# A change to a kernel

A Trainium2 kernel in raw Bass. Each change is traced through the code before it is run; then its result is given, and at the end why.

## The inputs

From the reference program:

~~~python
D_MODEL = 1024
BATCH = 1
SEQ = 1024
DEPTH = 1
DEC_BATCH = 8
DEC_SEQ = 8
PAST_LEN = 2048
PAGE_SIZE = 128
MLA_HEADS = 8
MLA_NOPE = 64
ROPE_DIM = 32
MLA_V = 64
Q_RANK = 256
KV_RANK = 128
RW_HEADS = 8
RW_HEAD_DIM = 64
RW_DIM = RW_HEADS * RW_HEAD_DIM
D_WLORA = 64
D_ALORA = 64
D_GLORA = 128
RW_COLS = 3 * RW_DIM + D_WLORA + D_ALORA + D_GLORA
D_MIX = MLA_HEADS * MLA_V + RW_DIM
IN_COLS = Q_RANK + KV_RANK + ROPE_DIM + RW_COLS
D_FF = 2816
ROPE_BASE = 10000.0
Q_BLOCK = 128
SM_SCALE = (MLA_NOPE + ROPE_DIM) ** -0.5
ALPHA = (2 * DEPTH) ** 0.25
BETA = (8 * DEPTH) ** -0.25
NEG = -1e30
LN_EPS = 1e-5
RMS_EPS = 1e-6
GN_EPS = 64e-5
kernel_name = 'hybrid_mla_rwkv7_macaron_deepnorm_step'
~~~

The reference program's inputs, by name, type and shape:

~~~text
x_prompt: float32 [1, 1024, 1024]
x_sample: float32 [8, 8, 1024]
cache_ckv: float32 [1, 160, 128, 128]
cache_krope: float32 [1, 160, 128, 32]
state_wkv: float32 [1, 8, 8, 64, 64]
state_shift: float32 [1, 8, 1792]
page_table: int32 [8, 16]
ln1_g: float32 [1, 1024]
ln1_b: float32 [1, 1024]
ffa_w_gate: float32 [1, 1024, 2816]
ffa_w_up: float32 [1, 1024, 2816]
ffa_w_down: float32 [1, 2816, 1024]
w_in: float32 [1, 1024, 2208]
q_norm_g: float32 [1, 256]
w_uq: float32 [1, 256, 8, 96]
kv_norm_g: float32 [1, 128]
w_uk: float32 [1, 128, 8, 64]
w_uv: float32 [1, 128, 8, 64]
shift_mu: float32 [1, 1792]
w0: float32 [1, 512]
w_lora_up: float32 [1, 64, 512]
a0: float32 [1, 512]
a_lora_up: float32 [1, 64, 512]
g_lora_up: float32 [1, 128, 512]
k_k: float32 [1, 512]
k_a: float32 [1, 512]
r_k: float32 [1, 8, 64]
lnx_g: float32 [1, 512]
lnx_b: float32 [1, 512]
w_out: float32 [1, 1024, 1024]
ln2_g: float32 [1, 1024]
ln2_b: float32 [1, 1024]
ffb_w_gate: float32 [1, 1024, 2816]
ffb_w_up: float32 [1, 1024, 2816]
ffb_w_down: float32 [1, 2816, 1024]
ln3_g: float32 [1, 1024]
ln3_b: float32 [1, 1024]
~~~

## The kernel

This version passes the check below. Parts that the changes do not touch are left out, as marked.

~~~python
import numpy as np
import concourse.bass as bass
from concourse import mybir
from contextlib import ExitStack
F32 = mybir.dt.float32
F32R = mybir.dt.float32r
I32 = mybir.dt.int32
ACT = mybir.ActivationFunctionType
ALU = mybir.AluOpType
AX = mybir.AxisListType
ds = bass.ds
D = 1024
P = 128
KD = D // P
# ... lines 15 to 19 left out
NT = NTP + 1
# ... lines 21 to 32 left out
def rows_of(t):
    return P if t < NTP else TS
# ... lines 35 to 40 left out
    def at(self, value):
        return value + self.base
# ... lines 43 to 47 left out
    def at(self, value):
        return self.sem.at(self.n + value)
class Chain:
    def __init__(self, sem):
        self.h, self.base, self.n, self.off = sem.h, sem.base, 0, 0
    def next(self):
        self.n += 1
        return self.off + self.n + self.base
# ... lines 56 to 63 left out
class LnSems:
    def __init__(self, nc, ctx):
# ... lines 66 to 68 left out
        self.scaled, self.gained, self.norm_made, self.gb_in = (sem(n) for n in ("scaled", "gained", "norm_made", "gb_in"))
        self.res_in = [sem(f"res_in{u}") for u in range(2)]
        self.stored = [sem(f"stored{u}") for u in range(ZS)]
class RowNorm:
    def __init__(self, nc, S, N, tiles, x_src, dst, g_dram, b_dram, bufs, half_sum):
        self.nc, self.S, self.N, self.tiles, self.x_src, self.dst = nc, S, N, tiles, x_src, dst
        self.g_dram, self.b_dram, self.half_sum = g_dram, b_dram, half_sum
        self.xt, self.zt, self.stats, self.mv, self.std, self.gb, self.bb = bufs
    def z(self, n):
        return self.zt[n % ZS][:rows_of(self.tiles[n]), :]
    def load_gains(self, sp):
        N = self.N
        sp.dma_start(self.gb, self.g_dram.to_broadcast([P, D])).then_inc(N.gb_in.h, 16)
        sp.dma_start(self.bb, self.b_dram.to_broadcast([P, D])).then_inc(N.gb_in.h, 16)
    def load_rows(self, sp, n):
        t, N = self.tiles[n], self.N
        if n >= 2:
            sp.wait_ge(N.z_made.h, N.z_made.at(2 * (n - 1)))
        sp.dma_start(self.xt[:rows_of(t), n % 2, :], self.x_src(t)).then_inc(N.res_in[n % 2].h, 16)
# ... lines 88 to 93 stand in the diff
        eng.wait_ge(q.h, q.at(16 * (n // ZS + 1)))
    def root(self, act, n):
        r, s, N = rows_of(self.tiles[n]), n % 2, self.N
        act.wait_ge(N.var_made.h, N.var_made.at(n + 1))
        self.nc.scalar.activation(self.std[:r, s, 0:1], self.mv[:r, s, 1:2], ACT.Sqrt, bias=self.S.ln_eps[:r, :]).then_inc(N.std_made.h, 1)
    def scale(self, act, n):
        r, s, z, N = rows_of(self.tiles[n]), n % 2, self.z(n), self.N
        act.wait_ge(N.scale_made.h, N.scale_made.at(n + 1))
        self.nc.scalar.activation(z, z, ACT.Identity, bias=self.std[:r, s, 1:2], scale=self.std[:r, s, 0:1]).then_inc(N.scaled.h, 1)
    def half(self, dve, chain, n, c):
        r, s, N = rows_of(self.tiles[n]), n % 2, self.N
        z, x, cols = self.z(n), self.xt[:r, s, :], slice(c * 512, (c + 1) * 512)
        if c == 0:
# ... lines 107 to 109 left out
            if n >= 2:
                dve.wait_ge(N.scaled.h, N.scaled.at(n - 1))
# ... lines 112 to 114 left out
        dve.wait_ge(chain.h, chain.next())
    def variance(self, dve, n):
        r, s, N = rows_of(self.tiles[n]), n % 2, self.N
        self.nc.vector.bn_aggr(self.mv[:r, s, :], self.stats[:r, s].rearrange("p a b -> p (a b)")).then_inc(N.var_made.h, 1)
    def inverse(self, dve, chain, n):
        r, s, N, std = rows_of(self.tiles[n]), n % 2, self.N, self.std
        dve.wait_ge(N.std_made.h, N.std_made.at(n + 1))
        self.nc.vector.reciprocal(std[:r, s, 0:1], std[:r, s, 0:1]).then_inc(chain.h, 1)
        dve.wait_ge(chain.h, chain.next())
        dve.wait_ge(N.var_made.h, N.var_made.at(n + 1))
        self.nc.vector.scalar_tensor_tensor(std[:r, s, 1:2], self.mv[:r, s, 0:1], -1.0, std[:r, s, 0:1], ALU.mult, ALU.mult).then_inc(
            N.scale_made.h, 1)
    def gain(self, dve, n):
        r, N = rows_of(self.tiles[n]), self.N
        z = self.z(n)[:, 0:D // 2]
        if n == 0:
            dve.wait_ge(N.gb_in.h, N.gb_in.at(32))
        dve.wait_ge(N.scaled.h, N.scaled.at(n + 1))
        self.nc.vector.tensor_tensor(z, z, self.gb[:r, 0:D // 2], ALU.mult).then_inc(N.gained.h, 1)
    def right(self, pool, chain, n):
        r, z, N = rows_of(self.tiles[n]), self.z(n), self.N
        if n == 0:
            pool.wait_ge(N.gb_in.h, N.gb_in.at(32))
        pool.wait_ge(N.scaled.h, N.scaled.at(n + 1))
        self.nc.gpsimd.tensor_tensor(z[:, D // 2:], z[:, D // 2:], self.gb[:r, D // 2:], ALU.mult).then_inc(chain.h, 1)
# ... lines 140 to 145 stand in the diff
PIECES = (((0, 512),), ((0, 288), (288, 288)))
HALF, LEFT, RIGHT = 544, 256, 288
NE = NF // 2
UNITS = 2 * NE
UP = 7 * UNITS
DSLOTS = 7 * NE
WSLOTS = DSLOTS + NE
SLOTS = UP + WSLOTS
# ... lines 154 to 157 left out
X_ORDER = (4, 0, 5, 1, 6, 2, 7, 3, 8)
# ... lines 159 to 165 left out
class FfnSems:
    def __init__(self, nc, ctx):
# ... lines 168 to 174 left out
        self.xraw_made, self.xs_made, self.xlo_made, self.slo_made = (sem(n) for n in ("xraw_made", "xs_made", "xlo_made", "slo_made"))
        self.t_made, self.w_hi, self.w_split, self.slot_done, self.o_done = (sem(n) for n in ("t_made", "w_hi", "w_split", "slot_done",
# ... lines 177 to 182 left out
        self.tok_hi, self.tok_lo, self.tok_done = Later(self.xhi_made, 3 * 5), Later(self.xlo_made, 3 * 5), Later(self.x_turned, NT)
# ... lines 184 to 187 left out
        self.scale_made, self.scaled, self.left_made, self.right_made = (sem(n) for n in ("scale_made", "scaled", "left_made",
                                                                                          "right_made"))
    def close(self):
        for s, n in ((self.x_turned, NT + 3), (self.xhi_made, 3 * 5 + 2), (self.shi_made, 4 * 5 + 4 * NE), (self.xraw_made, 5 + 4),
                     (self.xs_made, 4 * 5 + 4 * NE), (self.xlo_made, 3 * 5 + 2), (self.slo_made, 4 * 5 + 12), (self.t_made, 4 * UNITS + NT),
                     (self.w_hi, SLOTS), (self.w_split, SLOTS), (self.slot_done, UP + DSLOTS - LAST), (self.o_done, 4),
# ... lines 194 to 196 left out
                     (self.z_made, len(TAKEN)), (self.var_made, NT), (self.std_made, NT), (self.scale_made, NT), (self.scaled, NT),
# ... lines 198 to 212 left out
class FfnEnd:
    def __init__(self, Q, by_tile, row_scale, row_sum, row_norm, rows_right, store_rows):
        self.Q = Q
# ... lines 216 to 219 left out
    def split(self, eng):
        eng.wait_ge(self.Q.w_split.h, self.Q.w_split.at(SLOTS))
# ... lines 222 to 234 left out
def ffn(nc, S, blk, tag, x_src, wg, wu, wd, g_dram, b_dram, dst, scratch, before, last_stage):
    Q = S.ffn
# ... lines 237 to 239 left out
    with ExitStack() as ctx:
# ... lines 241 to 243 left out
        TB = sb("T", [P, 4 * 512])
# ... lines 245 to 270 left out
        ps = ctx.enter_context(nc.psum_tensor(f"ps_{tag}", [P, 8, 512], F32))
        T = TB[:].rearrange("p (j c) -> p j c", j=4)
        gb, bb = TB[:, :D], TB[:, D:2 * D]
# ... lines 274 to 366 left out
        def by_tile(pe, a):
            if a == 0:
                pe.wait_ge(Q.w_split.h, Q.w_split.at(SLOTS))
# ... lines 370 to 377 left out
        def scale(act, p):
            r, z = rows_of(ROWS[p]), z_of(ROWS[p])[:, edge(p):]
            act.wait_ge(Q.scale_made.h, Q.scale_made.at(p + 1))
            nc.scalar.activation(z, z, ACT.Identity, bias=std[:r, p % XS, 1:2], scale=std[:r, p % XS, 0:1]).then_inc(Q.scaled.h, 1)
# ... lines 382 to 385 left out
        def take(dve, name, a):
# ... lines 387 to 409 left out
            V.tensor_tensor(out, src, bank, ALU.add).then_inc(Q.z_made.h, 1)
        def half_stats(dve, chain, p, dh):
# ... lines 412 to 420 left out
            V.bn_stats(stats[:rows_of(t), p % XS, dh, :], z_half(t, dh)).then_inc(chain.h, 1)
            dve.wait_ge(chain.h, chain.next())
# ... lines 423 to 425 left out
        def inverse(dve, chain, p):
            r, s = rows_of(ROWS[p]), p % XS
            dve.wait_ge(Q.std_made.h, Q.std_made.at(p + 1))
            V.reciprocal(std[:r, s, 0:1], std[:r, s, 0:1]).then_inc(chain.h, 1)
            dve.wait_ge(chain.h, chain.next())
            dve.wait_ge(Q.var_made.h, Q.var_made.at(p + 1))
            V.scalar_tensor_tensor(std[:r, s, 1:2], mv[:r, s, 0:1], -1.0, std[:r, s, 0:1], ALU.mult, ALU.mult).then_inc(
                Q.scale_made.h, 1)
        def centred(dve, p):
# ... lines 435 to 438 left out
            V.scalar_tensor_tensor(z, z, mv[:r, s, 0:1], gb[:r, :edge(p)], ALU.subtract, ALU.mult).then_inc(Q.centred.h, 1)
        def left(dve, p):
# ... lines 441 to 443 left out
            V.scalar_tensor_tensor(z, z, std[:r, s, 0:1], bb[:r, :edge(p)], ALU.mult, ALU.add).then_inc(Q.left_made.h, 1)
# ... lines 445 to 453 left out
        def right(pool, chain, p):
            r, z = rows_of(ROWS[p]), z_of(ROWS[p])[:, edge(p):]
            pool.wait_ge(Q.scaled.h, Q.scaled.at(p + 1))
            nc.gpsimd.tensor_tensor(z, z, gb[:r, edge(p):], ALU.mult).then_inc(chain.h, 1)
            pool.wait_ge(chain.h, chain.next())
            nc.gpsimd.tensor_tensor(z, z, bb[:r, edge(p):], ALU.add).then_inc(Q.right_made.h, 1)
# ... lines 460 to 463 left out
        def _(sp):
            def load_x(k):
# ... lines 466 to 470 left out
                sp.dma_start(xin(k % 4)[:rows_of(t)], x_src(t)).then_inc(Q.x_in[k % 4].h, 16)
            def load_w(l):
                if l >= WB:
                    m = l - WB
                    last = 7 * (m // 2) + 6 if m < 2 * UNITS else UP + 2 * (m - 2 * UNITS) + 2
                    sp.wait_ge(Q.w_split.h, Q.w_split.at(last))
                out, arrived = wraw[:, l % WB, :], Q.w_in[l % WB].h
                if l < 2 * UNITS:
                    u, g = divmod(l, 2)
                    src, out = up[u % 2][:, :, u // 2 + g * NE, :], out.rearrange("p (k c) -> p k c", c=P)
                    sp.dma_start(out, src).then_inc(arrived, 16)
                elif l < 2 * UNITS + NE:
                    sp.dma_start(out.rearrange("p (a c) -> p a c", a=2), down[:, :, l - 2 * UNITS, :]).then_inc(arrived, 16)
                else:
                    for a in range(2):
                        i, j = divmod(2 * (l - 2 * UNITS - NE) + a + NE, NE)
                        src = {1: t_dram[3, j], 2: down[:, 0, NE + j, :], 3: down[:, 1, NE + j, :], 4: t_dram[0, j], 5: t_dram[1, j],
                               6: t_dram[2, j]}[i]
                        if i in (1, 4, 5, 6):
                            sp.wait_ge(Q.d_out.h, Q.d_out.at(16 * NE))
                        sp.dma_start(out[:, a * 512:(a + 1) * 512], src).then_inc(arrived, 16)
# ... lines 492 to 563 left out
            for s in range(DSLOTS):
# ... lines 565 to 574 left out
                if s == 22:
                    sp.wait_ge(Q.w_split.h, Q.w_split.at(UP))
                    sp.dma_start(gb, g_dram.to_broadcast([P, D])).then_inc(Q.gb_in.h, 16)
                    sp.dma_start(bb, b_dram.to_broadcast([P, D])).then_inc(Q.gb_in.h, 16)
# ... lines 579 to 587 left out
        def _(pe):
            def turn(k):
# ... lines 590 to 592 left out
                if before is None and j in (2, 3):
                    pe.wait_ge(Q.xlo_made.h, Q.xlo_made.at(3 * (j - 2) + (1 if k % 2 == 0 else 3)))
                if before is not None and j in (1, 2):
                    pe.wait_ge(Q.xlo_made.h, Q.xlo_made.at(3 * (j - 1) + (1 if k % 2 == 0 else 3)))
                if q == 0:
                    pe.wait_ge(Q.xlo_made.h, Q.xlo_made.at(3 * 3))
# ... lines 599 to 606 left out
            def up_slot(u, i):
                n = 7 * u + i
                if u == 0 and i in (0, 2):
                    pe.wait_ge(Q.xlo_made.h, Q.xlo_made.at(12 + {0: 2, 2: 3}[i]))
                elif u == 0 and i != 6:
                    if i == 1:
                        pe.wait_ge(Q.xlo_made.h, Q.xlo_made.at(15))
# ... lines 614 to 631 left out
                pe.wait_ge(Q.w_split.h, Q.w_split.at(n + 1))
# ... lines 633 to 680 left out
            def down_slot(i, j):
                pe.wait_ge(Q.w_split.h, Q.w_split.at(weights_of(i, j) + (2 if i == 0 else 1)))
# ... lines 683 to 688 left out
                        down_bank_free(i, a)
                    last = down_part(pe, i, j, a)
                if tokens and j < NE - 1:
                    last = token_part(i, j)
                last.then_inc(Q.product_done.h, 1)
            pe.wait_ge(S.const_ready.h, S.const_ready.at(1))
            if before is not None:
# ... lines 696 to 703 stand in the diff
            for i in range(7):
                for j in range(NE if i < 6 else NE - LAST):
                    down_slot(i, j)
            if last_stage:
                for a in range(4):
                    by_tile(pe, a)
        @blk.scalar
        def _(act):
            def copy(out, src):
                return nc.scalar.activation(out, src, ACT.Copy)
            def x_parts(j, first=None, second=None):
                q = ITEMS[j]
                a11, a12, a21, a22 = quadrants(q)
                act.wait_ge(Q.x_turned.h, Q.x_turned.at(min(2 * j + 1, NT)))
                if before is None and j in (2, 3):
                    act.wait_ge(Q.slo_made.h, Q.slo_made.at(4 * (j - 1)))
                if before is not None and j in (1, 2):
                    act.wait_ge(Q.slo_made.h, Q.slo_made.at(4 * j))
                if before is not None:
                    before.item(act, j)
                copy(sums(q, 2), a21).then_inc(Q.xraw_made.h, 1)
                for i, src in ((6, a22), (0, a11), (2, a12)):
                    if i == 0:
                        act.wait_ge(Q.x_turned.h, Q.x_turned.at(min(2 * j + 2, NT)))
                    copy(item_of(q, i, 0), src).then_inc(Q.xhi_made.h, 1)
# ... lines 729 to 735 stand in the diff
            def fill(n):
                wait_source(act, n)
                if n >= WC:
                    wait_weight_slot(act, n - WC)
                if before is not None and n in (WC - 2, WC - 1):
                    act.wait_ge(Q.slo_made.h, Q.slo_made.at(4 * 4))
                copy(W[:, n % WC, 0, :], source(n)).then_inc(Q.w_hi.h, 1)
# ... lines 743 to 873 left out
        def _(dve):
            chain = Chain(S.dve_chain)
            def x_parts(j, first=None, second=None):
                q = ITEMS[j]
                a11, a12, _, a22 = quadrants(q)
                made = Q.xs_made
                def low_part(i, src):
                    V.tensor_tensor(item_of(q, i, 1), src, item_of(q, i, 0).bitcast(F32), ALU.subtract).then_inc(Q.xlo_made.h, 1)
                dve.wait_ge(Q.xraw_made.h, Q.xraw_made.at(j + 1))
                dve.wait_ge(Q.xhi_made.h, Q.xhi_made.at(3 * j + (1 if q else 3)))
                V.tensor_tensor(sums(q, 0), sums(q, 2), a22, ALU.add).then_inc(made.h, 1)
                low_part(6, a22)
                if first is not None:
                    first()
                dve.wait_ge(made.h, made.at(4 * j + 1))
# ... lines 889 to 897 stand in the diff
                low_part(2, a12)
            def weight_sum(u, j):
                if j == 0 and u == 0:
                    dve.wait_ge(Q.slo_made.h, Q.slo_made.at(12))
                elif j == 0:
                    dve.wait_ge(Q.w_split.h, Q.w_split.at(7 * u))
                for g in range(2):
                    l = 2 * u + g
# ... lines 906 to 912 left out
            def fill(n):
# ... lines 914 to 920 left out
                V.tensor_tensor(W[:, n % WC, 1, :], source(n), W[:, n % WC, 0, :].bitcast(F32), ALU.subtract).then_inc(Q.w_split.h, 1)
            def add_first(u, j):
                dve.wait_ge(Q.snap_made.h, Q.snap_made.at(3 * u + j + 1))
                V.tensor_tensor(snap[:, j, :], snap[:, j, :], snap[:, 0, :], ALU.add).then_inc(chain.h, 1)
                dve.wait_ge(chain.h, chain.next())
            def combine(u, j):
# ... lines 927 to 936 left out
                V.tensor_tensor(out, part, pair_bank(bank), ALU.add).then_inc(made.h, 1)
# ... lines 938 to 946 left out
            def hidden_sums(e, part):
# ... lines 948 to 950 left out
                if part == 0:
                    dve.wait_ge(Q.h_made.h, Q.h_made.at(4 * e + 4))
                    V.tensor_tensor(s1, q[1], q[3], ALU.add).then_inc(Q.hs_made.h, 1)
# ... lines 954 to 966 left out
            def token_sum(name, dh, bank):
# ... lines 968 to 973 left out
                V.tensor_tensor(z, z, low[:TS, dh, :], ALU.add).then_inc(chain.h, 1)
                dve.wait_ge(chain.h, chain.next())
                V.tensor_tensor(z, z, ps[:TS, bank, :], ALU.add).then_inc(Q.z_made.h, 1)
# ... lines 977 to 1059 left out
        def _(pool):
# ... lines 1061 to 1068 left out
            def add_sum(t, dh, a):
                z = z_half(t, dh)
                G_.tensor_tensor(z, z, usum[:, a, :], ALU.add).then_inc(Q.added.h, 1)
            def sums_low(n, parts):
                q = ITEMS[n]
                for m in parts:
                    j = (3, 1, 4, 5)[m]
                    pool.wait_ge(Q.shi_made.h, Q.shi_made.at(4 * n + m + 1))
                    G_.tensor_tensor(item_of(q, j, 1), sums(q, m), item_of(q, j, 0).bitcast(F32), ALU.subtract).then_inc(Q.slo_made.h, 1)
# ... lines 1078 to 1137 left out
def in_projection(nc, S, blk, before, x_src, w_in, A, rope_tab, prep, pend, bon, lat, shift_out, ckv_out, krope_out, sems, late, first):
# ... lines 1139 to 1141 left out
    with ExitStack() as ctx:
# ... lines 1143 to 1175 left out
        ps = ctx.enter_context(nc.psum_tensor("ps_pj", [P, 8, 512], F32))
        x_in, w_arrived = [sem(f"x_in{u}") for u in range(XN)], [sem(f"w_in{u}") for u in range(WR)]
        x_turned, xhi_made, xlo_made = sem("x_turned"), sem("xhi_made"), sem("xlo_made")
        w_hi, w_split, step_done, c_done = sem("w_hi"), sem("w_split"), sem("step_done"), sem("c_done")
# ... lines 1180 to 1235 left out
        def _(sp):
            def load_x(n):
# ... lines 1238 to 1240 left out
                sp.dma_start(xin[:rows_of(n), n % XN, :], x_src(n)).then_inc(x_in[n % XN].h, 16)
            def load_w(s):
                if s >= 2 * NSEQ:
                    return
                if s >= WR:
                    sp.wait_ge(w_split.h, w_split.at(s - WR + 1))
                c = SEQ[s % NSEQ]
                if isinstance(c, tuple):
                    src = wM[:, 2 * c[1]:2 * c[1] + 2, :]
                    dst = wraw[:, s % WR, :2 * MLA_COLS].rearrange("p (k c) -> p k c", k=2)
                else:
                    src, dst = wT[:, :, c, :], wraw[:, s % WR, :].rearrange("p (k c) -> p k c", c=P)
                sp.dma_start(dst, src).then_inc(w_arrived[s % WR].h, 16)
# ... lines 1254 to 1281 left out
        def _(pe):
            def turn(n):
                pe.wait_ge(x_in[n % XN].h, x_in[n % XN].at(16 * (n // XN + 1)))
                if n in (2, 3):
                    pe.wait_ge(xlo_made.h, xlo_made.at(n - 1))
                if n in (4, 5):
                    pe.wait_ge(t1_made.h, t1_made.at(RWS))
                if n >= 6:
                    pe.wait_ge(xlo_made.h, xlo_made.at(n - 1))
# ... lines 1291 to 1294 left out
            def m_step(b, j):
                s = b * NSEQ + j
                pe.wait_ge(w_split.h, w_split.at(s + 1))
# ... lines 1298 to 1310 left out
            def c_step(b, i):
                s, r = b * NSEQ + i, rw_step(b, i)
                pe.wait_ge(w_split.h, w_split.at(s + 1))
# ... lines 1314 to 1367 left out
            for b in range(2):
# ... lines 1369 to 1382 left out
                pe.wait_ge(xlo_made.h, xlo_made.at(4 + 5 * b))
# ... lines 1384 to 1565 left out
        def _(dve):
            chain = Chain(S.dve_chain)
            V = nc.vector
            def x_lo(n):
                dve.wait_ge(xhi_made.h, xhi_made.at(n + 1))
                c = x_cols(n)
                V.tensor_tensor(xlo[:, :, c], turn_view(n), xhi[:, :, c].bitcast(F32), ALU.subtract).then_inc(xlo_made.h, 1)
# ... lines 1573 to 1579 left out
            def squares(b):
                for n, t in enumerate(BLOCKS[b]):
                    r = rows_of(t)
                    dve.wait_ge(c32_made.h, c32_made.at(t + 1))
                    for h, (o, w) in enumerate(((0, QR), (QR, KVR))):
# ... lines 1585 to 1589 left out
                        else:
                            last.then_inc(chain.h, 1)
                            dve.wait_ge(chain.h, chain.next())
            def inverse_roots(b):
# ... lines 1594 to 1596 left out
                dve.wait_ge(chain.h, chain.next())
            def normed(t):
# ... lines 1599 to 1607 left out
                V.tensor_tensor(nrm[:r, s, QR + KVR:], rot[:r, s, 0, :], rot[:r, s, 1, :], ALU.add).then_inc(nrm_made.h, 1)
# ... lines 1609 to 1635 left out
            def decays(b, p):
# ... lines 1637 to 1640 left out
                V.tensor_tensor_scan(cs[:, :n], scan_mask[:, :n], sig[:, p, :n], 0.0, ALU.mult, ALU.add).then_inc(chain.h, 1)
                dve.wait_ge(chain.h, chain.next())
# ... lines 1643 to 1647 left out
                dve.wait_ge(chain.h, chain.next())
                V.tensor_tensor(dm[:, :n], dd[:, :n], sig[:, p, :n], ALU.subtract).then_inc(dm_made.h, 1)
            def keys(b, p):
# ... lines 1651 to 1656 left out
                dve.wait_ge(chain.h, chain.next())
# ... lines 1658 to 1681 left out
            def finish(b, p):
# ... lines 1683 to 1685 left out
                dve.wait_ge(chain.h, chain.next())
# ... lines 1687 to 1691 left out
                dve.wait_ge(chain.h, chain.next())
# ... lines 1693 to 1708 left out
            V.tensor_scalar(omu[:], mu[:], -1.0, 1.0, ALU.mult, ALU.add).then_inc(omu_made.h, 1)
            V.tensor_scalar(oka[:], vecs[:, 3, :], -1.0, 1.0, ALU.mult, ALU.add).then_inc(omu_made.h, 1)
# ... lines 1711 to 1872 left out
            return ctx.enter_context(nc.sbuf_tensor(f"{name}_pi", shape, F32, side="right"))
# ... lines 1874 to 1898 left out
def mla_prompt(nc, S, blk, lat, A, y_mla, inputs, sems, before, late, first):
    QD = HD + ROPE
    used = first.used
    with ExitStack() as ctx:
# ... lines 1903 to 1913 left out
        ps = ctx.enter_context(nc.psum_tensor("ps_mp", [P, 8, 512], F32))
# ... lines 1915 to 1921 left out
        def heads(eng, body, before=None):
# ... lines 1923 to 2073 left out
        def _(dve):
# ... lines 2075 to 2081 left out
            def maxima(h, i):
# ... lines 2083 to 2085 left out
                nc.vector.tensor_tensor(diag, diag, causal[:], ALU.add).then_inc(chain.h, 1)
# ... lines 2087 to 2184 left out
def mla_sample(nc, S, blk, lat, I, y_mla, sems, before, finished, used, group0):
    QD = HD + ROPE
    M = H * NQ
    with ExitStack() as ctx:
# ... lines 2189 to 2202 left out
        ps = ctx.enter_context(nc.psum_tensor("ps_ms", [P, 8, 512], F32))
# ... lines 2204 to 2400 left out
        def _(dve):
# ... lines 2402 to 2405 left out
            def maxima(p):
# ... lines 2407 to 2412 left out
                V.tensor_tensor(new, new, causal8[:], ALU.add).then_inc(chain.h, 1)
                dve.wait_ge(chain.h, chain.next())
# ... lines 2415 to 2417 left out
                dve.wait_ge(chain.h, chain.next())
                V.reduce_max(m[:, u, :], mx[:, u, :], AX.X).then_inc(chain.h, 1)
                dve.wait_ge(chain.h, chain.next())
# ... lines 2421 to 2429 left out
            dve.wait_ge(chain.h, chain.next())
            V.tensor_tensor(rot[:, :, hi], q[:, :, lo], table(1, hi), ALU.mult).then_inc(chain.h, 1)
            dve.wait_ge(chain.h, chain.next())
            V.tensor_tensor(q, q, table(0, slice(0, ROPE)), ALU.mult).then_inc(chain.h, 1)
            dve.wait_ge(chain.h, chain.next())
            V.tensor_tensor(q, q, rot[:], ALU.add).then_inc(q_roped.h, 1)
# ... lines 2436 to 2438 left out
            for p in range(NPR):
# ... lines 2440 to 2443 left out
                dve.wait_ge(chain.h, chain.next())
                V.reciprocal(rl[:, u, :], rl[:, u, :]).then_inc(chain.h, 1)
                dve.wait_ge(chain.h, chain.next())
# ... lines 2447 to 2488 left out
            return ctx.enter_context(nc.sbuf_tensor(f"{name}_fg", shape, F32, side="right"))
# ... lines 2490 to 2496 left out
def rwkv(nc, S, blk, prep, pend, bon, state_wkv, A, y_rw, states_out, sems, before, finished, group0):
    NP = NTP
    W = 2 * CH
    with ExitStack() as ctx:
# ... lines 2501 to 2514 left out
        IF, Q = sb("IF", [P, H, W]), sb("Q", [P, H, W])
# ... lines 2516 to 2520 left out
        ps = ctx.enter_context(nc.psum_tensor("ps_rk", [P, 8, 512], F32))
# ... lines 2522 to 2535 left out
        var_made, root_made, inv_made, scaled = sem("var_made"), sem("root_made"), sem("inv_made"), sem("scaled")
# ... lines 2537 to 2571 left out
        def scale(act, g):
# ... lines 2573 to 2576 left out
            last.then_inc(scaled.h, 1)
        def variances(dve, chain, g):
# ... lines 2579 to 2584 left out
            dve.wait_ge(chain.h, chain.next())
# ... lines 2586 to 2588 left out
        def inverses(dve, chain, g):
            dve.wait_ge(root_made.h, root_made.at(g + 1))
            nc.vector.reciprocal(hsd[:, 0, :], hsd[:, 0, :]).then_inc(chain.h, 1)
            dve.wait_ge(chain.h, chain.next())
# ... lines 2593 to 2616 left out
        def _(pe):
# ... lines 2618 to 2716 left out
            def inverse(g):
                pe.wait_ge(f_made.h, f_made.at(g + 1))
                for h in range(H):
                    for k in range(2):
                        last = diag(ps[:, 4, h * W:(h + 1) * W], GD[:, h, 1], IF[:, h], k)
                last.then_inc(q_done.h, 1)
# ... lines 2723 to 2915 left out
        def _(act):
# ... lines 2917 to 2961 left out
            def inverse(g):
                act.wait_ge(q_done.h, q_done.at(g + 1))
                if g >= 1:
                    act.wait_ge(p_done.h, p_done.at(g))
                copy(Q[:].rearrange("p h c -> p (h c)"), ps[:, 4, :], ACT.Copy).then_inc(q_made.h, 1)
# ... lines 2967 to 3016 left out
        def _(dve):
# ... lines 3018 to 3039 left out
            def x_parts(g):
                dve.wait_ge(x_done.h, x_done.at(g + 1))
                if g >= 2:
                    dve.wait_ge(h_done.h, h_done.at(g - 1))
                V.tensor_tensor(X[:, g % 2], by_head(6).rearrange("p h (a c) -> p h a c", a=2), masks_of(3, 2), ALU.mult).then_inc(
                    x_made.h, 1)
            def power4(g):
# ... lines 3047 to 3050 left out
                V.tensor_tensor(M4[:, :, 0:2, :], by_head(6).rearrange("p h (a c) -> p h a c", a=2), L[:, :, 1:3, :], ALU.add).then_inc(
                    p4_made.h, 1)
            def power8(g):
                dve.wait_ge(p8_done.h, p8_done.at(g + 1))
                dve.wait_ge(p4_made.h, p4_made.at(g + 1))
                if not prompt(g):
                    dve.wait_ge(p_done.h, p_done.at(g))
                    V.tensor_tensor(Q[:], by_head(6)[:, :, :W], M4[:, :, 1, :], ALU.add).then_inc(p8_made.h, 1)
# ... lines 3059 to 3061 left out
                V.tensor_tensor(GI[:], by_head(6).rearrange("p h (a c) -> p h a c", a=2), M4[:, :, 1:3, :], ALU.add).then_inc(p8_made.h, 1)
            def corner(g):
# ... lines 3064 to 3066 left out
                V.tensor_tensor(IF[:], ps[:, 5, :].rearrange("p (h c) -> p h c", h=H), mask[:, 5:6, :].to_broadcast([P, H, W]),
                                ALU.add).then_inc(f_made.h, 1)
            def keys(g):
# ... lines 3070 to 3075 left out
                V.tensor_tensor(HR[:, g % 2].rearrange("p h (s t) -> p h s t", s=2), ends_of(by_head(4)), ends_of(KK[:, g % 2]),
                                ALU.add).then_inc(h_made.h, 1)
            def transitions(g, hf):
# ... lines 3079 to 3082 left out
                V.tensor_tensor(T[:, 2 * hf:2 * hf + 2].rearrange("p c q v -> p (c q) v"), by_head(2)[:, :, CH:96], one, ALU.add).then_inc(
                    t_made.h, 1)
            def reads(g, hf):
# ... lines 3086 to 3088 left out
                R = pairs_in(g)[:, :, 0, :]
# ... lines 3090 to 3165 left out
        def _(pool):
# ... lines 3167 to 3172 left out
            def start_sums(g):
# ... lines 3174 to 3176 left out
                V.tensor_tensor(L[:, :, 2, :], X[:, g % 2, :, 0, :], mask[:, 5:6, :].to_broadcast([P, H, W]), ALU.add).then_inc(s1_made.h, 1)
# ... lines 3178 to 3183 left out
            def gated(g):
# ... lines 3185 to 3191 left out
                pool.wait_ge(scaled.h, scaled.at(g + 1))
                V.tensor_tensor(of, of, lg[:], ALU.mult).then_inc(chain.h, 1)
                pool.wait_ge(chain.h, chain.next())
                pool.wait_ge(chain.h, chain.next())
                V.tensor_tensor(of, of, lb[:], ALU.add).then_inc(chain.h, 1)
                pool.wait_ge(chain.h, chain.next())
                V.tensor_tensor(of, of, vb[:], ALU.add).then_inc(chain.h, 1)
                pool.wait_ge(chain.h, chain.next())
# ... lines 3200 to 3259 left out
def out_projection(nc, S, sems, before, y_mla, y_rw, w_out, x_src, g_dram, b_dram, dst):
    tiles = X_ORDER
    wdr = w_out.rearrange("(k p) c -> p k c", p=P)
    WS = 5
    with ExitStack() as ctx:
# ... lines 3265 to 3269 left out
        wlo = [sb("wlo0", [P, KD - 3, D], F32R)]
        whi = sb("whi", [P, KD, D], F32R)
        zt = [sb(f"zt{u}", [P, D]) for u in range(ZS - 1)]
        sb("gap2", [P, 256])
        wlo.append(sb("wlo1", [P, 3, D], F32R))
        sb("gap3", [P, 384 + 7 * 8 * LEFT])
        y = sb("y", [P, 2, D])
        yhi, ylo = sb("yhi", [P, 2, KD, P], F32R), sb("ylo", [P, 2, KD, P], F32R)
        xt = sb("xt", [P, 2, D])
        zt.append(sb("zt2", [P, D]))
        stats, mv, std = sb("stats", [P, 2, 2, 6]), sb("mv", [P, 2, 2]), sb("std", [P, 2, 2])
        gb, bb = wraw[:, 3472:3472 + D], wraw[:, 3472 + D:3472 + 2 * D]
        ps = ctx.enter_context(nc.psum_tensor("ps_wo", [P, 8, 512], F32))
    R = {n: Sem(nc, sems, "wo_" + n) for n in ("y_turned", "yhi", "ylo", "m_done", "w_hi", "w_split")}
    w_in = [Sem(nc, sems, f"wo_w_in{u}") for u in range(WS)]
    y_in = [Sem(nc, sems, f"wo_y_in{u}") for u in range(2)]
    N = LnSems(nc, sems)
    def raw(k):
        return wraw[:, k % WS * D:(k % WS + 1) * D]
# ... lines 3289 to 3294 left out
    def half_sum(dve, n, c, z, x):
        dve.wait_ge(R["m_done"].h, R["m_done"].at(2 * n + c + 1))
        if n == 0:
            before.values_read(dve, NGR - 2 + c)
        return nc.vector.scalar_tensor_tensor(z, x, ALPHA, ps[:rows_of(tiles[n]), out_bank(n) + c, :], ALU.mult, ALU.add)
    norm = RowNorm(nc, S, N, tiles, x_src, dst, g_dram, b_dram, (xt, zt, stats, mv, std, gb, bb), half_sum)
    def turned(n):
        return ps[:, 4:6, :].rearrange("p b (k c) -> p (b k) c", c=P)[:, :, :rows_of(tiles[n])]
    class End:
        def sync(self, sp, load_x):
            def rows_in(n):
                t, s = tiles[n], n % 2
                r, rows = rows_of(t), slice(t * P, t * P + rows_of(t))
                if n >= 2:
                    sp.wait_ge(R["y_turned"].h, R["y_turned"].at(n - 1))
# ... lines 3310 to 3312 left out
            def load_w(k):
                if k >= WS:
                    sp.wait_ge(R["w_split"].h, R["w_split"].at(k - WS + 1))
                sp.dma_start(raw(k), wdr[:, k, :]).then_inc(w_in[k % WS].h, 16)
            rows_in(0)
            before.inputs_read(sp)
            for k in range(WS):
                load_w(k)
# ... lines 3321 to 3334 stand in the diff
                if n + 2 < NT:
                    rows_in(n + 2)
                if n in (1, 3):
# ... lines 3338 to 3343 stand in the diff
        def weights_read(self, sp):
            sp.wait_ge(R["m_done"].h, R["m_done"].at(2 * NT))
        def last_row(self, sp):
            norm.store(sp, NT - 1)
        def row_stored(self, sp, n):
            norm.wait_stored(sp, n)
        def tensor(self, pe, turn_x):
            def turn(n):
                r, s = rows_of(tiles[n]), n % 2
# ... lines 3353 to 3355 left out
                if n >= 1:
                    pe.wait_ge(R["ylo"].h, R["ylo"].at(n))
                for k in range(KD):
                    last = nc.tensor.transpose(ps[:, 4 + k // 4, (k % 4) * P:(k % 4) * P + r], y[:r, s, k * P:(k + 1) * P],
                                               S.ident[:r, :r])
                last.then_inc(R["y_turned"].h, 1)
            before.last_group(pe, lambda eng: turn(0))
            for n in range(NT):
                r, s = rows_of(tiles[n]), n % 2
                pe.wait_ge(R["ylo"].h, R["ylo"].at(n + 1))
# ... lines 3366 to 3372 left out
                for step in range(2 * KD):
                    c, k = (step % 2, step // 2) if n == 0 else divmod(step, KD)
                    if n >= 2 and k == 0:
                        pe.wait_ge(N.z_made.h, N.z_made.at(2 * (n - 1) + c + 1))
                    if n == 0 and c == 0:
                        pe.wait_ge(R["w_split"].h, R["w_split"].at(k + 1))
                    for m, (a, b) in enumerate(((yhi, w_high_at), (yhi, w_low_at), (ylo, w_high_at))):
                        last = nc.tensor.matmul(ps[:r, out_bank(n) + c, :], a[:, s, k, :r], b(k)[:, c * 512:(c + 1) * 512],
                                                start=(k == 0 and m == 0), stop=(k == KD - 1 and m == 2))
                    if k == KD - 1:
                        last.then_inc(R["m_done"].h, 1)
                    if k == 3 and n < 3 and c == (1 if n == 0 else 0):
                        turn(n + 1)
                    if k == KD - 1 and c == 0 and 2 <= n < NT - 1:
                        turn_x(n - 2)
        def banks_free(self, pe):
            pe.wait_ge(N.z_made.h, N.z_made.at(2 * NT))
            pe.wait_ge(R["ylo"].h, R["ylo"].at(NT))
        def item(self, act, j):
            if j == 0:
                act.wait_ge(R["w_split"].h, R["w_split"].at(KD))
                before.rows_landed(act)
            if j == 2:
                act.wait_ge(R["m_done"].h, R["m_done"].at(2 * NT))
                norm.wait_stored(act, NT - 2)
                norm.wait_stored(act, NT - 3)
            if j == 3:
                act.wait_ge(N.z_made.h, N.z_made.at(2 * NT))
        def scalar(self, act, x_parts):
            def y_high(n):
                r, s = rows_of(tiles[n]), n % 2
                act.wait_ge(R["y_turned"].h, R["y_turned"].at(n + 1))
                if n >= 2:
                    act.wait_ge(R["m_done"].h, R["m_done"].at(2 * (n - 1)))
                nc.scalar.activation(yhi[:, s, :, :r], turned(n), ACT.Copy).then_inc(R["yhi"].h, 1)
            def w_high(k):
                act.wait_ge(w_in[k % WS].h, w_in[k % WS].at(16 * (k // WS + 1)))
                nc.scalar.activation(w_high_at(k), raw(k), ACT.Copy).then_inc(R["w_hi"].h, 1)
            def norm_rows(n):
                norm.root(act, n)
                norm.scale(act, n)
# ... lines 3414 to 3419 left out
            for k in range(4, KD):
# ... lines 3421 to 3424 left out
            for n in range(2, NT):
                if n in (5, 7):
                    x_parts(n // 2 - 2)
# ... lines 3428 to 3430 left out
            x_parts(2, lambda: norm.root(act, NT - 1), lambda: norm.scale(act, NT - 1))
        def vector(self, dve, chain, x_parts):
            def y_low(n):
                r, s = rows_of(tiles[n]), n % 2
                dve.wait_ge(R["yhi"].h, R["yhi"].at(n + 1))
                nc.vector.tensor_tensor(ylo[:, s, :, :r], turned(n), yhi[:, s, :, :r].bitcast(F32), ALU.subtract).then_inc(R["ylo"].h, 1)
            def w_low(k):
                dve.wait_ge(R["w_hi"].h, R["w_hi"].at(k + 1))
                nc.vector.tensor_tensor(w_low_at(k), raw(k), w_high_at(k).bitcast(F32), ALU.subtract).then_inc(R["w_split"].h, 1)
# ... lines 3440 to 3449 left out
            for k in range(6, KD):
# ... lines 3451 to 3453 left out
            for n in range(NT):
                norm.half(dve, chain, n, 0)
                if n in (3, 5):
                    x_parts(n // 2 - 1)
                norm.half(dve, chain, n, 1)
                norm.variance(dve, n)
                if n < NT - 1:
                    norm.inverse(dve, chain, n)
                if n + 2 < NT:
# ... lines 3463 to 3477 stand in the diff
        def sem(name):
            return Sem(nc, ctx, name)
        self.const_ready = sem("const_ready")
        self.dve_chain = sem("dve_chain")
        self.pool_chain = sem("pool_chain")
        self.ffn = FfnSems(nc, ctx)
        self.nrm_out = [sem(f"nrm_out{u}") for u in range(2)]
        self.attn_out = [sem(f"attn_out{u}") for u in range(2)]
# ... lines 3486 to 3490 left out
    def turn_ident(self, nc, unused, count):
        for _ in range(count):
            nc.tensor.transpose(unused, self.ident[:], self.ident[:])
def make_constants(nc, S, blk):
    @blk.gpsimd
    def _(pool):
        chain = Chain(S.pool_chain)
        nc.gpsimd.memset(S.ident[:], 0.0).then_inc(chain.h, 1)
        pool.wait_ge(chain.h, chain.next())
        nc.gpsimd.memset(S.ln_eps[:], LN_EPS).then_inc(chain.h, 1)
        pool.wait_ge(chain.h, chain.next())
        nc.gpsimd.memset(S.ln_eps4[:], 4 * LN_EPS).then_inc(chain.h, 1)
        pool.wait_ge(chain.h, chain.next())
        nc.gpsimd.memset(S.rms_eps[:], RMS_EPS).then_inc(chain.h, 1)
        pool.wait_ge(chain.h, chain.next())
        nc.gpsimd.memset(S.gn_eps[:], GN_EPS).then_inc(chain.h, 1)
        pool.wait_ge(chain.h, chain.next())
# ... lines 3508 to 3510 left out
def program(nc, A, O):
    def scratch(name, shape):
        return nc.dram_tensor(name, shape, F32, kind="Internal").ap()
    def tile_of(a):
        return lambda t: a[t * P:t * P + rows_of(t), :]
    def tiles_of(prompt, sample):
        return lambda t: prompt[t * P:(t + 1) * P, :] if t < NTP else sample[:, :]
    x1, x2 = scratch("x1", (T, D)), scratch("x2", (T, D))
# ... lines 3519 to 3523 left out
        S = Shared(nc, ctx)
# ... lines 3525 to 3593 left out
~~~

## The check

Each version is built for the chip and then run in the instruction-level simulator with its race detector on. The run must end, and the outputs must be finite and agree with the reference within bounds. A version can fail by a data race, a semaphore race, a deadlock, NaN or inf, wrong values, a read of memory that it has not written, or a refusal by the build. The simulator fills memory that was never written with NaN and refuses most reads of bytes that still belong to an earlier tile. The race detector takes semaphore waits and drains, with what follows from them, as order. Queue order serves between TensorE's matmuls and transposes, except in the row-tile case below; on another engine it does not order a compute instruction's write after an earlier compute instruction's read, whatever the distance. It also counts as data races, when nothing orders them, two engines on one PSUM bank and 32-partition quadrant, reads included; two matmuls from different row tiles of one tiling mode into one bank and quadrant; and two Pool instructions in which different Q7 cores both read or both write the same 16 partitions, the cores being counted from each operand's start partition. A wait on an engine's compute instruction covers its earlier compute instructions. Most reads of SBUF or PSUM bytes last written under another tensor's name are refused, padding included.

## Change 1, to the kernel above

~~~diff
--- before.py
+++ after.py
@@ -88,6 +88,7 @@
     def store(self, sp, n):
         N = self.N
         sp.wait_ge(N.norm_made.h, N.norm_made.at(n + 1))
+        sp.wait_ge(N.gained.h, N.gained.at(n + 1))
         sp.dma_start(self.dst(self.tiles[n]), self.z(n)).then_inc(N.stored[n % ZS].h, 16)
     def wait_stored(self, eng, n):
         q = self.N.stored[n % ZS]
@@ -140,6 +141,20 @@
         pool.wait_ge(chain.h, chain.next())
         pool.wait_ge(N.gained.h, N.gained.at(n + 1))
         self.nc.gpsimd.tensor_tensor(z, z, self.bb[:r, :], ALU.add).then_inc(N.norm_made.h, 1)
+    def left_half(self, dve, chain, n):
+        r, N = rows_of(self.tiles[n]), self.N
+        z = self.z(n)[:, 0:D // 2]
+        dve.wait_ge(N.scaled.h, N.scaled.at(n + 1))
+        self.nc.vector.tensor_tensor(z, z, self.gb[:r, 0:D // 2], ALU.mult).then_inc(chain.h, 1)
+        dve.wait_ge(chain.h, chain.next())
+        self.nc.vector.tensor_tensor(z, z, self.bb[:r, 0:D // 2], ALU.add).then_inc(N.gained.h, 1)
+    def right_half(self, pool, chain, n):
+        r, N = rows_of(self.tiles[n]), self.N
+        z = self.z(n)[:, D // 2:]
+        pool.wait_ge(N.scaled.h, N.scaled.at(n + 1))
+        self.nc.gpsimd.tensor_tensor(z, z, self.gb[:r, D // 2:], ALU.mult).then_inc(chain.h, 1)
+        pool.wait_ge(chain.h, chain.next())
+        self.nc.gpsimd.tensor_tensor(z, z, self.bb[:r, D // 2:], ALU.add).then_inc(N.norm_made.h, 1)
 XS, WB, WC, HR, HC, LAST = 5, 4, 8, 8, 8, 6
 WR = 3
 BLOCKS = ((0, 1, 2, 3), (4, 5, 6, 7, 8))
@@ -696,8 +711,11 @@
                 before.tensor(pe, turn)
                 before.banks_free(pe)
             for k in range(0 if before is None else 6, NT):
+                if before is not None and k == NT - 1:
+                    S.turn_ident(nc, ps[:, 2, :P], 28)
                 turn(k)
-            S.turn_ident(nc, ps[:, 2, :P], 28)
+            if before is None:
+                S.turn_ident(nc, ps[:, 2, :P], 28)
             for u in range(UNITS):
                 for i in range(7):
                     up_slot(u, i)
@@ -729,7 +747,7 @@
                 if first is not None:
                     first()
                 for m, i in enumerate((3, 1, 4, 5)):
-                    if m == 1 and second is not None:
+                    if m == 0 and second is not None:
                         second()
                     act.wait_ge(Q.xs_made.h, Q.xs_made.at(4 * j + m + 1))
                     copy(item_of(q, i, 0), sums(q, m)).then_inc(Q.shi_made.h, 1)
@@ -889,9 +907,9 @@
                 dve.wait_ge(Q.xhi_made.h, Q.xhi_made.at(3 * j + 2))
                 V.tensor_tensor(sums(q, 1), sums(q, 0), a11, ALU.subtract).then_inc(made.h, 1)
                 V.tensor_tensor(sums(q, 2), a11, sums(q, 2), ALU.subtract).then_inc(made.h, 1)
-                low_part(0, a11)
                 if second is not None:
                     second()
+                low_part(0, a11)
                 dve.wait_ge(made.h, made.at(4 * j + 2))
                 dve.wait_ge(Q.xhi_made.h, Q.xhi_made.at(3 * j + 3))
                 V.tensor_tensor(sums(q, 3), a12, sums(q, 1), ALU.subtract).then_inc(made.h, 1)
@@ -3321,14 +3339,15 @@
             rows_in(1)
             before.store(sp, NGR - 4)
             before.store(sp, NGR - 3)
+            load_w(WS)
             before.store_states(sp)
             before.products(sp)
-            for k in range(WS, KD):
+            for k in range(WS + 1, KD):
                 load_w(k)
             for n in range(NT):
                 norm.load_rows(sp, n)
                 if n == 0:
-                    sp.wait_ge(R["w_split"].h, R["w_split"].at(KD))
+                    sp.wait_ge(R["w_split"].h, R["w_split"].at(WS))
                     norm.load_gains(sp)
                 if n >= 2:
                     norm.store(sp, n - 2)
@@ -3338,6 +3357,8 @@
                     before.store(sp, NGR - 2 + n // 2)
                 if n == 5:
                     before.landed(sp)
+                if n == 2:
+                    sp.wait_ge(R["w_split"].h, R["w_split"].at(KD))
                 if 2 <= n < NT - 1:
                     load_x(n - 2)
             norm.store(sp, NT - 2)
@@ -3463,15 +3484,14 @@
                     y_low(n + 2)
                 if n < NT - 1:
                     norm.gain(dve, n)
-            x_parts(2, lambda: norm.inverse(dve, chain, NT - 1), lambda: norm.gain(dve, NT - 1))
+            x_parts(2, lambda: norm.inverse(dve, chain, NT - 1), lambda: norm.left_half(dve, chain, NT - 1))
         def pool(self, pool, chain, sums_low):
             for n in range(NT - 1):
                 if n in (3, 5):
                     sums_low(n // 2 - 1, range(4))
                 norm.right(pool, chain, n)
-            sums_low(2, range(2))
-            norm.right(pool, chain, NT - 1)
-            sums_low(2, range(2, 4))
+            norm.right_half(pool, chain, NT - 1)
+            sums_low(2, range(4))
     return End()
 class Shared:
     def __init__(self, nc, ctx):
~~~

### Trace

1. Hunks in order.
- `store`: adds a wait on `gained` ≥ n+1 before the row's DMA.
- `left_half`, `right_half`: new; `z`, `gb`, `bb` by column halves, with `gained`, `norm_made` and both chains.
- FFN tensor queue: with `before` set, 28 transposes into `ps[:, 2, :P]` move from after turn(8) to before it.
- Act `x_parts`: `second` (scale of row 8) moves from m=1 to m=0.
- DVE `x_parts`: `low_part(0, a11)` goes behind `second`.
- Out-projection SP: load_w(5) goes ahead of `store_states` and `products`; the gains wait drops from `w_split` 8 to 5; the wait for 8 moves to n=2, before load_x(0).
- End of `vector` and `pool`: row 8 uses the new halves, and Pool runs all of `sums_low(2, ...)` after its half.

2. Gains. `raw(k)` starts at column (k % 5)*1024. `gb` is 3472..4495 and `bb` 4496..5519, so they touch slots 3 (3072..4095) and 4 (4096..5119) plus 400 columns past the slots. Steps 5, 6, 7 use slots 0, 1, 2. Slots 3 and 4 are last read by k=3 and k=4. `w_low(k)` waits `w_hi` ≥ k+1, so `w_split` ≥ 5 covers the Act and DVE reads if k runs upward; that loop's start is left out. The tail 5120..5519 has its earlier owner in left-out lines; `before.products(sp)` still stands ahead of the gains.

3. load_w(5) waits `w_split` ≥ 1 and writes slot 0, already filled by load_w(0). Could SP block there for ever? It would need w_low(0) to depend on `store_states` or `products`. The opening of `vector` is left out; no printed line gives such a dependency. load_x(0) at n=2 still follows the wait for 8, so that protection is intact.

4. Row 8 arithmetic, NT = 9. DVE: wait `scaled` ≥ 9, left columns times `gb`, chain wait, plus `bb`, increment `gained` to 9. Pool does the same on columns 512..1023 and raises `norm_made` to 9. The columns are disjoint. `gb_in` was awaited at n=0 by both engines. The inputs are SBUF tensors starting at partition 0, which is legal for both. Is each read-after-write ordered? The `chain.next()` waits sit between multiply and add. The store needs both semaphores: `norm_made` alone would no longer cover the left half, and the added `sp.wait_ge(N.gained.h, N.gained.at(n + 1))` closes that.

5. Do later overwriters of `gb`, `bb` or `z` lose cover? Row 8's z is covered by its store. After left_half, DVE issues `low_part(0)` and the fourth sum, `xs_made` 12; `shi_made` 12 waits for that and `slo_made` 12 waits for `shi_made` 12. So a wait on `slo_made` 16, as in `fill`, covers both halves.

6. Deadlock around x_parts(2). Act: xraw 3, xhi 7, 8, 9, root (needs `var_made` 9, raised before DVE enters x_parts), scale (needs `scale_made` 9), then shi 9 to 12. DVE: sum 0 and low 6, inverse after `std_made` 9, sums 1 and 2, left_half after `scaled` 9, low 0, sum 3, low 2. Act's scale needs no DVE work beyond inverse. Pool waits `scaled` 9, then shi 9 to 12. No circle. Counts stay: xlo 7, 8, 9 still mean quadrants 6, 0, 2.

7. Now the transposes into bank 2. The old order was turn(6), turn(7), turn(8), then 28 into bank 2; the new one is turn(6), turn(7), 28 into bank 2, turn(8). Which waits did turn(8) provide? `if q == 0: pe.wait_ge(Q.xlo_made.h, Q.xlo_made.at(3 * 3))`. q is 0 for the item of tile 8: DVE's `(1 if q else 3)` waits for all xhi of that item, fitting a single small tile. So turn(8) waits until item 2 (j=2) is entirely read from PSUM, and the old 28 transposes inherited that wait.

8. Who owns bank 2 before then? One turned 128-row tile is 8*128 = 1024 fp32 per partition, two banks; a pair needs four. The out-projection's y turns hold banks 4 and 5. Its output for n ≥ 2 waits `z_made` ≥ 2(n-1)+c+1: at n=2, c=0 that is 3, row 1's own half. So rows 1 to 8 share one output pair. During those rows 2 + 2 + 4 = 8 banks are full. Items 0, 1, 2 share one set of four, as j=1 and j=2 wait for the preceding item's xlo. Item 3 (turns 6, 7) shows no xlo wait, only `banks_free` (`z_made` 18, `ylo` 9), so it takes banks 4, 5 and the output pair.

9. Is bank 2 in item 3's set? In the passing version the 28 transposes follow turns 6 and 7 while item 3 may still be unread, and would have destroyed its data. So bank 2 belongs to the set of items 0 to 2, and item 2 sits there until xlo 9. The bank formulas are left out; this rests on the count and the printed waits.

10. Does another wait order the moved transposes after item 2's readers? PE has passed `z_made` 18 and `ylo` 9. DVE raises `z_made` 18 in half(8, 1), before it enters x_parts(2), where it reads a22, a11 and a12. Act's copy of a21 comes after `item(act, 2)`, which waits `m_done` 18 and the stores of rows 7 and 6. Turns 6 and 7 also need their x rows loaded, hence rows 6 and 7 stored, which does not show xraw 3 or xlo 9. If SP issued `last_row` ahead of load_x(7), `norm_made` 9 would imply scale(8) and thus Act's copies, but low_part(0) now runs after left_half, and sum 3 and low 2 later still. That SP order is left out.

11. So TensorE writes bank 2 while Act or DVE may still read item 2 from it. The Trainium skill's PSUM page says that two engines on one bank and quadrant at once are not arbitrated and raise a collision, whatever the addresses; columns 0..127 would also lose item 2's values. The transposes are 128 columns wide and touch all four quadrants. Only if bank 2 is a21 or a22 and SP holds load_x(7) behind `last_row` would an unseen order save it.

12. Weighing: the halves, the store wait, x_parts and the gains slots hold. The fault met first is the unordered PSUM access of the 28 transposes to bank 2 against item 2's reads, since the `xlo_made` 9 wait now comes after them. Early gains over the 400-column tail is a lesser doubt. The forecast is a data race, with some room for left-out SP order or bank layout.

Verdict before the run: it fails with a data race (chance of passing: 36 in 100).

### Result

The version failed with a data race.

~~~text
PsumBankConflict: PSUM bank conflict (core 0): PE WRITE(ps_b) and the earlier Activation READ(ps_b) both use PSUM bank 2, partitions 0-31, and nothing orders them: the earlier instruction is Activation instruction #1282 and engine PE is only synchronized with Activation instructions through #1281.
Prior Instruction I-30768 : ACT Activation wait:S[wo_stored0]>=48 out=[dt.float32@T_b_set+1024:[[2048, 128], [1, 512]]] in=[dt.float32@ps_b_set+1024:[[4096, 128], [1, 512]], 0, 1, 0] func=ActivationFunctionType.Copy  update:S[ff_xraw_made]++1
Current Instruction I-25392 :  PE Matmult out=[dt.float32@ps_b_set+1024:[[4096, 128], [1, 128]]] in=[dt.float32@ident_set:[[128, 128], [1, 128]], dt.float32@ident_set:[[128, 128], [1, 128]]] start_tensor_calc=True stop_tensor_calc=True is_transpose=True tile_size=(128, 128) tile_position=(0, 0) 
~~~

## Trying a fix

Steps 7 to 11 found this. PE's 28 transposes write `ps_b` bank 2, columns 1024 to 1151, unordered after Activation #1282, the copy of a21 that raises `ff_xraw_made`; PE knows only #1281. A wait for `xlo_made` 9 must precede them, since the other banks likely hold live data.

~~~diff
--- before.py
+++ after.py
@@ -713,4 +713,5 @@
             for k in range(0 if before is None else 6, NT):
                 if before is not None and k == NT - 1:
+                    pe.wait_ge(Q.xlo_made.h, Q.xlo_made.at(3 * 3))
                     S.turn_ident(nc, ps[:, 2, :P], 28)
                 turn(k)
~~~

DVE raises `xlo_made` to 9 after its last read of item 2, having waited for `xraw_made` 3 and `xhi_made` 9, so Act's reads are covered too. turn(8) waits for the same count right afterwards, so no new circle arises. The transposes stay ahead of turn(8). What remains open is a later fault that the stop hid, likely around reuse of the gains or of row 8's buffers. Chance of passing: 85 in 100.

The patched version passed the check.

The run confirms that the patched version passes the check; it was not run on a chip. The patch cures the fault: the transposes now follow item 2's PSUM reads. It orders more than the fault needs, and the try's "must" is too strong. The message's copy reads all 512 columns of bank 2 as a21, and DVE's printed `x_parts` does not read a21. By the printed lines a wait for `xraw_made` 3 would order that copy before the transposes; that version was not run. The wait for `xlo_made` 9 gives up the overlap of the transposes with that split, since `turn(8)` waits for the same count, but keeps them ahead of `turn(8)`. The try's reason against another bank is a guess at left-out lines. The forecast's later fault did not appear; no run tested the other hunks alone.

## Why change 1 failed

The deciding rule comes from the message and the Trainium skill's PSUM page: two engines on one bank and quadrant need an order. Before the change, the `if q == 0:` wait inside `turn(8)` gave it, because the transposes stood behind that call on the same queue. By that page a chip would be harmed too: an overlap raises `PSUM_COLLISION`, and an early transpose also overwrites columns of a21 not yet copied.

The trace in hindsight. The forecast before the first run was right, and steps 7 to 9 and 11 decided it. Step 9 inferred the owner of bank 2 without the bank formulas. The message confirms that item 2 is read there: the read raises `ff_xraw_made` after `wo_stored0` ≥ 48, which is row 6's store, awaited in `item(act, 2)`. Step 11 is too wide where it lets DVE read bank 2: the bank holds a21, which only Act's copy reads. The later DVE reads that step 10 lists are of a11 and a12, so they do not bear on this bank.

Step 10's "hence rows 6 and 7 stored" and the SP order of `last_row` rest on left-out lines; the message shows that no such order covers this read. The early gains over the 400-column tail, step 12's lesser doubt, also stand in the patched version, so the check accepts them.

To carry over. When filler TensorE writes into a PSUM bank are moved ahead of another step on the same queue, list the waits inside the step they used to follow, and check that the last accesses by other engines to the bank and quadrants they write are still ordered before them.
